# A change to a kernel

A Trainium2 kernel in raw Bass. Each change is traced through the code before it is run; then its result is given, and at the end why.

## The inputs

From the reference program:

~~~python
D_MODEL = 1024
BATCH = 1
SEQ = 1024
DEPTH = 2
N_EVEN = (DEPTH + 1) // 2
N_ODD = DEPTH // 2
NORM_EPS = 1e-6
A_HEADS = 4
A_DK = 128
A_DV = 128
A_WIDTH = A_HEADS * A_DK
A_CHUNK = 32
B_HEADS = 4
B_HD = 128
B_WIDTH = B_HEADS * B_HD
B_DILATIONS = ((128, 1), (512, 4), (2048, 16))
ROPE_THETA = 10000.0
IN_AB_WIDTH = 4 * A_WIDTH + 3 * B_WIDTH
MIX_WIDTH = A_WIDTH + B_WIDTH
C_GROUP = 16
C_GROUPS = D_MODEL // C_GROUP
C_STATE = 64
C_CHUNK = 128
C_MIN_NEG_RE = -1e-4
MEM_LEN = 256
X_HEADS = 4
X_HD = D_MODEL // X_HEADS
D_FF = -(-8 * D_MODEL // (3 * 256)) * 256
kernel_name = "hybrid_hgrn2_dilated_s5_block"
_drawn_inputs = setup_inputs
def setup_inputs(seed: int = 0) -> dict:
    key = jax.random.key(seed)
    ks = jax.random.split(key, 24)
    f32 = jnp.float32
    nrm = lambda k, shape, scale: jax.random.normal(k, shape, f32) * scale
    return {
        "x": nrm(ks[0], (BATCH, SEQ, D_MODEL), 1.0),
        "mem": nrm(ks[1], (BATCH, MEM_LEN, D_MODEL), 1.0),
        "norm_w": 1.0 + nrm(ks[2], (DEPTH, 6, D_MODEL), 0.05),
        "mem_norm_w": 1.0 + nrm(ks[3], (DEPTH, D_MODEL), 0.05),
        "ab_w_in": nrm(ks[4], (N_EVEN, D_MODEL, IN_AB_WIDTH), D_MODEL ** -0.5),
        "ab_w_out": nrm(ks[5], (N_EVEN, MIX_WIDTH, D_MODEL), MIX_WIDTH ** -0.5),
        "hgrn_lb_logits": nrm(ks[6], (DEPTH + 1, A_WIDTH), 0.1),
        "hgrn_out_norm_w": 1.0 + nrm(ks[7], (N_EVEN, A_WIDTH), 0.05),
        "s5_lambda_re": -0.5 + nrm(ks[8], (N_ODD, C_GROUPS, C_STATE), 0.01),
        "s5_lambda_im": np.pi * jnp.arange(C_STATE, dtype=f32) + nrm(ks[9], (N_ODD, C_GROUPS, C_STATE), 0.01),
        "s5_log_dt": jax.random.uniform(ks[10], (N_ODD, C_GROUPS), f32, math.log(1e-3), math.log(1e-1)),
        "s5_b_re": nrm(ks[11], (N_ODD, C_GROUPS, C_STATE, C_GROUP), (2 * C_GROUP) ** -0.5),
        "s5_b_im": nrm(ks[12], (N_ODD, C_GROUPS, C_STATE, C_GROUP), (2 * C_GROUP) ** -0.5),
        "s5_c_re": nrm(ks[13], (N_ODD, C_GROUPS, C_GROUP, C_STATE), 2.0 ** -0.5),
        "s5_c_im": nrm(ks[14], (N_ODD, C_GROUPS, C_GROUP, C_STATE), 2.0 ** -0.5),
        "s5_d": nrm(ks[15], (N_ODD, D_MODEL), 1.0),
        "s5_w_glu": nrm(ks[16], (N_ODD, D_MODEL, 2 * D_MODEL), D_MODEL ** -0.5),
        "xattn_wq": nrm(ks[17], (DEPTH, D_MODEL, D_MODEL), D_MODEL ** -0.5),
        "xattn_wkv": nrm(ks[18], (DEPTH, D_MODEL, 2 * D_MODEL), D_MODEL ** -0.5),
        "xattn_wo": nrm(ks[19], (DEPTH, D_MODEL, D_MODEL), D_MODEL ** -0.5),
        "ffn_w_in": nrm(ks[20], (DEPTH, D_MODEL, 2 * D_FF), D_MODEL ** -0.5),
        "ffn_w_out": nrm(ks[21], (DEPTH, D_FF, D_MODEL), D_FF ** -0.5),
    }
def setup_inputs(seed=0):
    import zlib
    import numpy as np
    out = dict(_drawn_inputs(seed))
    spreads = {}
    factors = {}
    for name, (base, spread) in spreads.items():
        noise = np.random.default_rng([zlib.crc32(name.encode()), seed]).standard_normal(out[name].shape)
        drawn = base * np.exp(spread * noise) if base else spread * noise
        out[name] = __import__('jax').numpy.asarray(drawn.astype(out[name].dtype))
    for name, factor in factors.items():
        out[name] = (out[name] * factor).astype(out[name].dtype)
    return out
~~~

## The kernel

This version passes the check below. Parts that the changes do not touch are left out, as marked.

~~~python
from contextlib import ExitStack, contextmanager
import concourse.bass as bass
import numpy as np
from concourse import mybir
F32 = mybir.dt.float32
F32R = mybir.dt.float32r
ALU = mybir.AluOpType
ACT = mybir.ActivationFunctionType
AX = mybir.AxisListType.X
ds = bass.ds
P = 128
D = 1024
L = 1024
LAYERS = 2
KT = D // P
# ... lines 16 to 20 left out
HEADS = 4
# ... lines 22 to 25 left out
X_SCALE = 256 ** -0.5
# ... lines 27 to 38 left out
ONW = LBL + 3 * HEADS
SD = ONW + HEADS
# ... lines 41 to 50 left out
ALIASES = (("product", 2), ("w_split", 2), ("lin_out", 2), ("sum_out", 2), ("acc_sum", 2), ("x_taken", 2), ("y2_added", 2))
# ... lines 52 to 57 left out
class Counts:
# ... lines 59 to 63 left out
    def at(self, name, k=1):
        return self.c[name].next(k)
# ... lines 66 to 68 left out
    def repeat(self, n, **per):
        with self.eng.Fori(0, n) as i:
            for name, c in self.c.items():
                c.i, c.per, c.base = i, per.get(name, 0), c.n
            yield i
            for name, c in self.c.items():
                assert c.n - c.base == c.per, (name, c.n - c.base, c.per)
                c.i, c.n = None, c.base + c.per * n
def program(nc, t):
    with ExitStack() as ctx:
# ... lines 79 to 96 left out
        eps = place("eps", [P, 2], F32, 161 * KB + 640)
        lbt = place("lbt", [P, 8 * HEADS], F32, 161 * KB + 704)
# ... lines 99 to 106 left out
        zg = place("zg", [P, L], F32, 12 * KB)
        gk = place("gk", [P, L], F32, 16 * KB)
        gb = place("gb", [P, L], F32, 20 * KB)
        ge = place("ge", [P, L], F32, 24 * KB)
# ... lines 111 to 128 left out
        hp = place("hp", [P, HEADS, 3], F32, X0 + 1536 + 160)
# ... lines 130 to 172 left out
        bank = [ctx.enter_context(nc.psum_tensor(f"bank{i}", [P, 1024], F32)) for i in range(4)]
        lin = bank[0:2]
        wide = bank[2:4]
        names = ("par_in x_in con_in mem_in out_done w_load0 w_load1 w_hi_done w_ready w_used lin_free out_full "
                 "out_free setup lb_max lb_exp sq_done sq_free stat_full sqrt_done diag_done spread_full tmp_done rstd_m_done rstd_done x_done hi_done "
                 "h_ready v_step g_step f_exp f_sig f_kept f_log b_scan b_exp q_dec b_neg y_zero "
                 "k_inv b_left b_left_exp k_end g_exp a1_full a1_out ctr_full st_done ao_full "
                 "ao_out s_full s_max p_exp p_sum p_ready t_full t_out bo_full bo_out vt_full vt_out o_sq o_stat "
                 "o_root o_done rope_done s5_in s5_exp s5_mag s5_abs s5_trig s5_made s5_kept  x_sent ops_in ops_out0 ops_out1 x_back u_done u_out0 u_out1 u_in0 u_in1 wt_in0 wt_in1 wr_done dr_done m1_full m1a_out m1b_out x_full x_out pw_in d_in0 d_in1 k_full k_out t_in0 t_in1 yt_full yt_out scan_done y2_full y2_out y_sent0 y_sent1 yT_in0 yT_in1 g_in g_done sg_done glu_done m_hi_done m_ready silu_done hid_done hid_hi_done hid_ready")
# ... lines 182 to 198 left out
        def _(sp):
# ... lines 200 to 206 left out
            def load(parity, dst, src):
                sp.wait_ge(s.w_ready, w.at("w_ready"))
# ... lines 209 to 222 left out
            with w.repeat(HEADS, w_ready=8) as h:
                for j in range(7):
                    columns(j % 2, win, h * P + j * AW)
                w.skip("w_ready")
            wout = w_view("ab_w_out")
            with w.repeat(KT // 2, w_ready=2) as i:
                for j in range(2):
                    columns(j, wout, i * (2 * P) + j * P)
            for layer in range(LAYERS):
                wq, wkv, wo = w_view("xattn_wq", layer), w_view("xattn_wkv", layer), w_view("xattn_wo", layer)
                with w.repeat(HEADS, w_ready=6) as h:
# ... lines 234 to 239 left out
                with w.repeat(KT // 2, w_ready=2) as i:
# ... lines 241 to 252 left out
                with w.repeat(FC // 2, w_ready=12) as i:
# ... lines 254 to 281 left out
                with w.repeat(KT // 2 - 1, wr_done=2) as i:
# ... lines 283 to 302 left out
                with w.repeat(KT // 2 - 2, k_out=2) as i:
# ... lines 304 to 309 left out
                with w.repeat(KT // 2 - 1, dr_done=2) as i:
# ... lines 311 to 323 left out
                with w.repeat(KT - 1, w_ready=2) as i:
# ... lines 325 to 330 left out
        def _(act):
            w = Counts(act, sems)
            A = nc.scalar.activation
            def split(parity):
                act.wait_ge((s.w_load0, s.w_load1)[parity], w.at(f"w_load{parity}", 16))
                act.wait_ge(s.w_used, w.at("w_used"))
                A(w_hi[:, parity], w_raw[:, parity], ACT.Copy).then_inc(s.w_hi_done, 1)
            def factor(pre):
# ... lines 339 to 343 left out
                A(root8[:], wide[1][:, 0:KT], ACT.Sqrt, bias=eps[:, 0:1], scale=1.0 / D).then_inc(s.sqrt_done, 1)
                for lo_, hi_ in ((0, HALF), (HALF, L)):
                    act.wait_ge(s.spread_full, w.at("spread_full"))
                    ins = A(rstd[:, lo_:hi_], wide[0][:, lo_:hi_], ACT.Copy)
                ins.then_inc(s.rstd_done, 1)
            def prenorm(layer, which, k):
                A(h_hi[:, k], x[:, k], ACT.Copy, scale=nw(layer, which, k)).then_inc(s.hi_done, 1)
# ... lines 351 to 366 left out
            def out_projection():
                with w.repeat(KT // 2, product=2, w_used=2, w_load0=16, w_load1=16, sq_free=2) as i:
                    for j in range(2):
                        act.wait_ge(s.w_used, w.at("product"))
# ... lines 371 to 374 left out
                        split(j)
                w.skip("lin_out", KT)
            act.wait_ge(s.setup, w.at("setup"))
            act.wait_ge(s.par_in, w.at("par_in", 32))
            act.wait_ge(s.mem_in, w.at("mem_in", 16))
            A(m_sq[:], m_raw[:], ACT.Square).then_inc(s.sq_done, 1)
            act.wait_ge(s.sq_done, w.at("sq_done"))
            act.wait_ge(s.x_in, w.at("x_in", 16))
            for k in range(KT):
                prenorm(0, 0, k)
            act.wait_ge(s.stat_full, w.at("stat_full"))
            A(rstd_m[:], lin[1][:, 0:MEM], ACT.Sqrt, bias=eps[:, 0:1], scale=1.0 / D).then_inc(s.sqrt_done, 1)
            factor(True)
            act.wait_ge(s.lb_max, w.at("lb_max"))
            A(lbt[:, 4:16], lbt[:, 4:16], ACT.Exp).then_inc(s.lb_exp, 1)
            act.wait_ge(s.s5_in, w.at("s5_in", 32))
            A(sv[:, 0], sp_in[:, 2], ACT.Exp).then_inc(s.s5_exp, 1)
            act.wait_ge(s.s5_mag, w.at("s5_mag"))
            A(sv[:, 3], sv[:, 1], ACT.Exp).then_inc(s.s5_abs, 1)
            A(sv[:, 4], sv[:, 2], ACT.Abs).then_inc(s.s5_abs, 1)
            act.wait_ge(s.s5_abs, w.at("s5_abs", 2))
            A(sv[:, 5], sv[:, 2], ACT.Sin).then_inc(s.s5_trig, 1)
            A(sv[:, 6], sv[:, 4], ACT.Sin, scale=-1.0, bias=eps[:, 1:2]).then_inc(s.s5_trig, 1)
            split(0)
            split(1)
            with w.repeat(HEADS, product=8, w_used=8, w_load0=64, w_load1=48, lin_out=7, f_sig=1, f_kept=1, b_scan=1,
                          q_dec=1, b_left=1, vt_full=1, s_max=8, t_full=8, ao_full=8, bo_full=8,
                          ao_out=8, o_stat=1) as h:
                act.wait_ge(s.w_used, w.at("product"))
                split(0)
                act.wait_ge(s.w_used, w.at("product"))
                split(1)
                act.wait_ge(s.lin_free, w.at("lin_out", 2))
                A(zf[:], zf[:], ACT.Exp, scale=-1.0).then_inc(s.f_exp, 1)
                act.wait_ge(s.w_used, w.at("product"))
                split(0)
                act.wait_ge(s.f_sig, w.at("f_sig"))
                A(ge[:], zf[:], ACT.Ln).then_inc(s.f_log, 1)
                A(gk[:], zf[:], ACT.Copy, scale=-1.0, bias=1.0).then_inc(s.f_kept, 1)
                act.wait_ge(s.b_scan, w.at("b_scan"))
                A(ge[:], gb[:], ACT.Exp).then_inc(s.b_exp, 1)
                act.wait_ge(s.f_kept, w.at("f_kept"))
                A(zf[:], gb[:], ACT.Exp, scale=-1.0).then_inc(s.b_neg, 1)
                act.wait_ge(s.w_used, w.at("product"))
                split(1)
                act.wait_ge(s.q_dec, w.at("q_dec"))
                act.wait_ge(s.b_left, w.at("b_left"))
                A(ge[:], ge[:], ACT.Exp).then_inc(s.b_left_exp, 1)
                act.wait_ge(s.lin_free, w.at("lin_out", 2))
                A(gb[:], zg[:], ACT.Exp, scale=-1.0).then_inc(s.g_exp, 1)
                act.wait_ge(s.w_used, w.at("product"))
                split(0)
                w.skip("lin_out", 3)
                w.skip("w_used")
                act.wait_ge(s.w_used, w.at("product", 3))
                split(0)
                split(1)
                def a_out(T):
                    act.wait_ge(s.ao_full, w.at("ao_full"))
                    A(zi[:, T * P:(T + 1) * P], lin[1][:, 0:P], ACT.Copy).then_inc(s.ao_out, 1)
                def b_out(T):
                    act.wait_ge(s.bo_full, w.at("bo_full"))
                    A(y[:, ds(h + HEADS, 1), T * P:(T + 1) * P].rearrange("p k t -> p (k t)"),
                      lin[1][:, HALF:HALF + P], ACT.Copy).then_inc(s.bo_out, 1)
                def tile_out(T):
                    a_out(T)
                    act.wait_ge(s.t_full, w.at("t_full"))
                    A(probT[:, 0:T + 1].rearrange("p k q -> p (k q)"), wide[1][:, 0:(T + 1) * P],
                      ACT.Copy).then_inc(s.t_out, 1)
                    b_out(T)
                act.wait_ge(s.vt_full, w.at("vt_full"))
                A(vtok_b[:].rearrange("p k d -> p (k d)"), wide[1][:], ACT.Copy).then_inc(s.vt_out, 1)
                for T in range(KT):
                    W = (T + 1) * P
                    act.wait_ge(s.s_max, w.at("s_max"))
                    A(prob[:, T % 2, 0:W], prob[:, T % 2, 0:W], ACT.Exp, bias=stat[:, T % 2, 1:2], scale=B_SCALE,
                      accum_out=stat[:, T % 2, 2:3]).then_inc(s.p_exp, 1)
                    if T:
                        tile_out(T - 1)
                tile_out(KT - 1)
# ... lines 455 to 461 stand in the diff
            split_y()
            out_projection()
            boundary(0, 2)
            for layer in range(LAYERS):
                act.dma_start(m_raw[:], mem_d).then_inc(s.mem_in, 16)
                act.wait_ge(s.mem_in, w.at("mem_in", 16))
                for k in range(KT):
                    c = MNW + layer * KT + k
                    A(m_hi[:, k], m_raw[:, k], ACT.Copy, scale=par[:, c:c + 1]).then_inc(s.m_hi_done, 1)
                with w.repeat(HEADS, product=6, w_used=6, w_load0=48, w_load1=48, vt_full=1, s_max=4, t_full=4,
                              bo_full=4) as h:
                    for j in range(6):
                        act.wait_ge(s.w_used, w.at("product"))
                        split(j % 2)
                    act.wait_ge(s.vt_full, w.at("vt_full"))
                    A(xvt[:].rearrange("p k d -> p (k d)"), wide[0][:, 0:HALF], ACT.Copy).then_inc(s.vt_out, 1)
                    def softmax(p):
                        act.wait_ge(s.s_max, w.at("s_max"))
                        for i in range(2):
                            c = (p % 2) * HALF + i * MEM
                            ins = A(xp[:, p % 2, i], wide[0][:, c:c + MEM], ACT.Exp, bias=xstat[:, p % 2, 1, i:i + 1],
                                    scale=X_SCALE, accum_out=xstat[:, p % 2, 2, i:i + 1])
                        ins.then_inc(s.p_exp, 1)
                    def transposed(p):
                        act.wait_ge(s.t_full, w.at("t_full"))
                        A(xpT[p // 2][:, :, (p % 2) * MEM:(p % 2 + 1) * MEM],
                          wide[1][:, (p % 2) * HALF:(p % 2 + 1) * HALF].rearrange("p (k q) -> p k q", k=2),
                          ACT.Copy).then_inc(s.t_out, 1)
                    def output(half):
                        for j in range(2):
                            act.wait_ge(s.bo_full, w.at("bo_full"))
                            A(y[:, ds(h * 2 + j, 1), half * HALF:(half + 1) * HALF].rearrange("p k t -> p (k t)"),
                              lin[half][:, j * HALF:(j + 1) * HALF], ACT.Copy).then_inc(s.bo_out, 1)
                    softmax(0)
                    softmax(1)
                    for p in range(2):
                        transposed(p)
                        softmax(p + 2)
                    output(0)
                    transposed(2)
                    transposed(3)
                    output(1)
                w.skip("lin_out", 6 * HEADS)
                act.wait_ge(s.bo_out, w.at("bo_out", 4 * HEADS))
                split_y()
                out_projection()
                boundary(layer, 4)
                def up(c):
                    for j in range(2):
                        act.wait_ge(s.w_used, w.at("product"))
                        split(0)
                        act.wait_ge(s.lin_free, w.at("lin_out"))
                        A(f_act[:], gate[:], ACT.Silu).then_inc(s.silu_done, 1)
                        act.wait_ge(s.w_used, w.at("product"))
                        w.skip("lin_out")
                        split(1)
                        act.wait_ge(s.hid_done, w.at("hid_done"))
                        A(hid_hi[:, 2 * (c % 2) + j], f_act[:], ACT.Copy).then_inc(s.hid_hi_done, 1)
                def down(c, last):
                    for j in range(2):
                        act.wait_ge(s.w_used, w.at("product"))
                        if not last:
                            split(j)
                        if c == FC - 1:
                            for n in range(4 * j, 4 * j + 4):
                                act.wait_ge(s.out_free, w.at("sum_out"))
                                act.wait_ge(s.sq_free, w.at("sq_free"))
                                A(sq[:, n % 2], y[:, n], ACT.Square).then_inc(s.sq_done, 1)
                        else:
                            w.skip("sum_out", 4)
                up(0)
                with w.repeat(FC // 2, product=12, w_used=12, w_load0=96, w_load1=96, lin_out=8, hid_done=4,
                              sum_out=16):
                    up(1)
                    down(0, False)
                    up(0)
                    down(1, False)
                down(FC - 1, layer == LAYERS - 1)
                if layer == LAYERS - 1:
# ... lines 541 to 543 left out
                with w.repeat(KT // 2, m1_full=4):
# ... lines 545 to 549 left out
                A(kpad[:, :, 0:7 * GC], ident[0:16, 0:112].unsqueeze(1).to_broadcast([16, 8, 112]), ACT.Copy,
                  scale=0.0)
# ... lines 552 to 559 left out
                def toeplitz(b, k):
                    act.wait_ge(s.yt_full, w.at("yt_full"))
                    A(ub[:, :, ds(k * 8, 8)], wide[b][:].rearrange("p (g t j) -> p t g j", g=8, t=2),
# ... lines 563 to 565 left out
                with w.repeat(KT // 2 - 1, k_full=2, t_in0=128, t_in1=128, yt_full=2) as i:
# ... lines 567 to 582 left out
                with w.repeat(KT // 2, product=4, w_used=4, w_load0=32, w_load1=32, glu_done=2, sq_free=2) as i:
                    for b in range(2):
                        act.wait_ge(s.w_used, w.at("product"))
                        split(0)
                        act.wait_ge(s.w_used, w.at("product"))
# ... lines 588 to 596 left out
        def _(dve):
            w = Counts(dve, sems)
            V = nc.vector
            def step(ins):
                ins.then_inc(s.v_step, 1)
                dve.wait_ge(s.v_step, w.at("v_step"))
            def split(parity):
                dve.wait_ge(s.w_hi_done, w.at("w_hi_done"))
                V.tensor_tensor(w_lo[:, parity], w_raw[:, parity], w_hi[:, parity].bitcast(F32),
                                ALU.subtract).then_inc(s.w_ready, 1)
            def factor():
                dve.wait_ge(s.sqrt_done, w.at("sqrt_done"))
                step(V.reciprocal(root8[:], root8[:]))
# ... lines 610 to 613 left out
            def low(src, k, scale=None):
                dve.wait_ge(s.hi_done, w.at("hi_done"))
                if scale is None:
                    V.tensor_tensor(h_lo[:, k], src[:, k], h_hi[:, k].bitcast(F32), ALU.subtract).then_inc(s.h_ready, 1)
                else:
                    V.scalar_tensor_tensor(h_lo[:, k], src[:, k], scale, h_hi[:, k].bitcast(F32), ALU.mult,
# ... lines 620 to 622 left out
            def boundary(layer, post, nlayer, pre, blocked=False):
                factor()
                w.skip("rstd_done")
                for k in range(KT):
                    dve.wait_ge(s.tmp_done, w.at("tmp_done"))
                    xk_, tk = x[:, k], tmp[:, k % 2]
                    if blocked:
                        xk_, tk = xk_.rearrange("p (j s) -> p j s", s=SB), natural(tk)
                    V.scalar_tensor_tensor(xk_, tk, nw(layer, post, k), xk_, ALU.mult,
                                           ALU.add).then_inc(s.x_done, 1)
                    if pre is not None and k:
                        low(x, k - 1, nw(nlayer, pre, k - 1))
                w.skip("x_done", KT)
                if pre is not None:
                    low(x, KT - 1, nw(nlayer, pre, KT - 1))
                    factor()
                    dve.wait_ge(s.rstd_done, w.at("rstd_done"))
            def split_y():
                for k in range(KT):
                    low(y, k)
            def out_projection():
                with w.repeat(KT // 2, w_hi_done=2):
                    for j in range(2):
                        split(j)
                w.skip("lin_out", KT)
                w.skip("product", KT)
            V.memset(ones[:], 1.0)
            V.memset(eps[:, 1:2], float(np.pi / 2))
            V.memset(eps[:, 0:1], EPS).then_inc(s.setup, 1)
            dve.wait_ge(s.par_in, w.at("par_in", 32))
            lg = par[:, LBL:LBL + 3 * HEADS]
            step(V.tensor_tensor(lbt[:, 0:4], lg[:, 0:4], lg[:, 4:8], ALU.max))
            step(V.tensor_tensor(lbt[:, 0:4], lbt[:, 0:4], lg[:, 8:12], ALU.max))
            V.tensor_tensor(lbt[:, 4:16].rearrange("p (r h) -> p r h", r=3), lg.rearrange("p (r h) -> p r h", r=3),
                            lbt[:, 0:4].unsqueeze(1).to_broadcast([P, 3, 4]), ALU.subtract).then_inc(s.lb_max, 1)
            dve.wait_ge(s.x_in, w.at("x_in", 16))
            for k in range(KT):
                low(x, k, nw(0, 0, k))
            dve.wait_ge(s.sqrt_done, w.at("sqrt_done"))
            V.reciprocal(rstd_m[:], rstd_m[:]).then_inc(s.rstd_m_done, 1)
            dve.wait_ge(s.rstd_m_done, w.at("rstd_m_done"))
            factor()
            dve.wait_ge(s.rstd_done, w.at("rstd_done"))
            dve.wait_ge(s.lb_exp, w.at("lb_exp"))
            step(V.tensor_tensor(lbt[:, 16:20], lbt[:, 4:8], lbt[:, 8:12], ALU.add))
            step(V.tensor_tensor(lbt[:, 16:20], lbt[:, 16:20], lbt[:, 12:16], ALU.add))
            step(V.reciprocal(lbt[:, 20:24], lbt[:, 16:20]))
            step(V.tensor_tensor(hp[:, :, 0], lbt[:, 4:8], lbt[:, 20:24], ALU.mult))
            step(V.tensor_scalar(hp[:, :, 1], hp[:, :, 0], -1.0, 1.0, ALU.mult, ALU.add))
            step(V.tensor_copy(hp[:, :, 2], par[:, ONW:ONW + HEADS]))
            dve.wait_ge(s.s5_in, w.at("s5_in", 32))
            dve.wait_ge(s.s5_exp, w.at("s5_exp"))
            step(V.tensor_scalar(sv[:, 7], sp_in[:, 0], -1e-4, None, ALU.min))
            V.tensor_tensor(sv[:, 1], sv[:, 0], sv[:, 7], ALU.mult)
            step(V.tensor_tensor(sv[:, 2], sv[:, 0], sp_in[:, 1], ALU.mult))
            step(V.tensor_scalar(sv[:, 12], sv[:, 2], 1.0 / TWO_PI, None, ALU.mult))
            step(V.tensor_scalar(sv[:, 12], sv[:, 12], ROUND, None, ALU.add))
            step(V.tensor_scalar(sv[:, 12], sv[:, 12], -ROUND, None, ALU.add))
            for part in TURN:
                step(V.scalar_tensor_tensor(sv[:, 2], sv[:, 12], -part, sv[:, 2], ALU.mult, ALU.add))
            V.tensor_scalar(sv[:, 2], sv[:, 2], PI_IN, -PI_IN, ALU.min, ALU.max).then_inc(s.s5_mag, 1)
            dve.wait_ge(s.s5_trig, w.at("s5_trig", 2))
            step(V.tensor_tensor(sv[:, 8], sv[:, 3], sv[:, 6], ALU.mult))
            step(V.tensor_tensor(sv[:, 13], sv[:, 3], sv[:, 5], ALU.mult))
            step(V.tensor_scalar(sv[:, 9], sv[:, 13], sgn[:, 0:1], None, ALU.mult))
            step(V.tensor_scalar(sv[:, 14], sv[:, 8], -1.0, None, ALU.add))
            step(V.tensor_tensor(sv[:, 0], sv[:, 7], sv[:, 7], ALU.mult))
            step(V.tensor_tensor(sv[:, 1], sp_in[:, 1], sp_in[:, 1], ALU.mult))
            step(V.tensor_tensor(sv[:, 0], sv[:, 0], sv[:, 1], ALU.add))
            step(V.reciprocal(sv[:, 0], sv[:, 0]))
            step(V.tensor_tensor(sv[:, 1], sv[:, 14], sv[:, 7], ALU.mult))
            step(V.tensor_tensor(sv[:, 2], sv[:, 13], sp_in[:, 1], ALU.mult))
            step(V.tensor_tensor(sv[:, 1], sv[:, 1], sv[:, 2], ALU.add))
            step(V.tensor_tensor(sv[:, 10], sv[:, 1], sv[:, 0], ALU.mult))
            step(V.tensor_tensor(sv[:, 1], sv[:, 13], sv[:, 7], ALU.mult))
            step(V.tensor_tensor(sv[:, 2], sv[:, 14], sp_in[:, 1], ALU.mult))
            step(V.tensor_tensor(sv[:, 1], sv[:, 1], sv[:, 2], ALU.subtract))
            step(V.tensor_tensor(sv[:, 1], sv[:, 1], sv[:, 0], ALU.mult))
            V.tensor_scalar(sv[:, 11], sv[:, 1], sgn[:, 0:1], None, ALU.mult).then_inc(s.s5_made, 1)
            dve.wait_ge(s.con_in, w.at("con_in", 96))
            V.tensor_tensor(cosr[:], cosr[:], rstd[:], ALU.mult)
            V.tensor_tensor(sinr[:], sinr[:], rstd[:], ALU.mult)
# ... lines 705 to 711 stand in the diff
                V.tensor_tensor(zq[:], lin[0][:], rstd[:], ALU.mult).then_inc(s.lin_free, 1)
                split(0)
                dve.wait_ge(s.w_used, w.at("product"))
                V.tensor_tensor(zf[:], lin[1][:], rstd[:], ALU.mult).then_inc(s.lin_free, 1)
                split(1)
                dve.wait_ge(s.f_exp, w.at("f_exp"))
                step(V.tensor_scalar(zf[:], zf[:], 1.0, None, ALU.add))
                step(V.reciprocal(zf[:], zf[:]))
                V.tensor_scalar(zf[:], zf[:], cur[:, 1:2], cur[:, 0:1], ALU.mult, ALU.add).then_inc(s.f_sig, 1)
                dve.wait_ge(s.w_used, w.at("product"))
                V.tensor_tensor(zi[:], lin[0][:], rstd[:], ALU.mult).then_inc(s.lin_free, 1)
                split(0)
                dve.wait_ge(s.f_log, w.at("f_log"))
                V.tensor_tensor_scan(gb[:], first[:], ge[:], 0.0, ALU.mult, ALU.add).then_inc(s.b_scan, 1)
                dve.wait_ge(s.b_exp, w.at("b_exp"))
                V.tensor_copy(dec[:], ge[:].rearrange("p (c t) -> p c t", t=CH)[:, :, CH - 1])
                V.tensor_tensor(zq[:], zq[:], ge[:], ALU.mult).then_inc(s.q_dec, 1)
                dve.wait_ge(s.w_used, w.at("product"))
                V.tensor_tensor(zg[:], lin[1][:], rstd[:], ALU.mult).then_inc(s.lin_free, 1)
# ... lines 731 to 741 stand in the diff
                    dve.wait_ge(s.lin_free, w.at("lin_out", (5, 1)[j]))
                    V.tensor_tensor(dst[:], dst[:], prob[:, 0], ALU.add).then_inc(s.rope_done, 1)
# ... lines 744 to 754 stand in the diff
                for T in range(KT):
                    W = (T + 1) * P
                    dve.wait_ge(s.a1_full, w.at("a1_full"))
                    if T >= 2:
                        dve.wait_ge(s.ao_full, w.at("ao_full"))
                    dve.wait_ge(s.s_full, w.at("s_full"))
                    V.tensor_copy(vtok[:, T % 2], lin[0][:, P:2 * P])
                    V.copy_predicated(scm[:, T % 2], causal[:].bitcast(mybir.dt.uint32), lin[0][:, 0:P])
                    V.tensor_tensor(vblk, lin[0][:, P:2 * P].unsqueeze(1).to_broadcast([P, 4, P]),
                                    blk[:].unsqueeze(2).to_broadcast([P, 4, P]), ALU.mult)
                    V.tensor_copy(ktok[:], lin[0][:, 2 * P:3 * P]).then_inc(s.a1_out, 1)
                    step(V.tensor_tensor_reduce(prob[:, T % 2, 0:W], wide[0][:, 0:W], logc[:, L - W:L], 1.0, -3e38,
                                                ALU.add, ALU.max, stat[:, T % 2, 0:1]))
                    V.tensor_scalar(stat[:, T % 2, 1:2], stat[:, T % 2, 0:1], -B_SCALE, None, ALU.mult).then_inc(s.s_max, 1)
                    dve.wait_ge(s.ctr_full, w.at("ctr_full"))
                    for c in range(4):
                        n = 4 * T + c
                        ins = V.scalar_tensor_tensor(states[:, (n + 1) % 8], states[:, n % 8], dec[:, n:n + 1],
                                                     lin[0][:, HALF + c * P:HALF + (c + 1) * P], ALU.mult, ALU.add)
                        if c < 3:
                            step(ins)
                        else:
                            ins.then_inc(s.st_done, 1)
                            dve.wait_ge(s.st_done, w.at("st_done"))
                    dve.wait_ge(s.p_exp, w.at("p_exp"))
# ... lines 780 to 785 stand in the diff
                                       ALU.mult, ALU.mult).then_inc(s.o_done, 1)
                dve.wait_ge(s.o_done, w.at("o_done"))
            dve.wait_ge(s.bo_out, w.at("bo_out", KT * HEADS))
            split_y()
            out_projection()
            dve.wait_ge(s.x_in, w.at("x_in", 16))
            boundary(0, 1, 0, 2)
            for layer in range(LAYERS):
                for k in range(KT):
                    dve.wait_ge(s.m_hi_done, w.at("m_hi_done"))
                    c = MNW + layer * KT + k
                    V.scalar_tensor_tensor(m_lo[:, k], m_raw[:, k], par[:, c:c + 1], m_hi[:, k].bitcast(F32),
                                           ALU.mult, ALU.subtract).then_inc(s.m_ready, 1)
                with w.repeat(HEADS, product=6, w_hi_done=6, s_full=4, p_exp=4, v_step=4):
                    for j in range(6):
                        dve.wait_ge(s.w_used, w.at("product"))
                        if j < 2:
                            V.tensor_tensor(xq[:, j], lin[j][:], rstd[:], ALU.mult).then_inc(s.lin_free, 1)
                        else:
                            V.tensor_tensor((xk, xv)[j // 4][:, j % 2], lin[j % 2][:, 0:MEM], rstd_m[:],
                                            ALU.mult).then_inc(s.lin_free, 1)
                        split(j % 2)
                    def largest(p):
                        dve.wait_ge(s.s_full, w.at("s_full"))
                        step(V.tensor_reduce(xstat[:, p % 2, 0],
                                             wide[0][:, (p % 2) * HALF:(p % 2 + 1) * HALF].rearrange("p (i m) -> p i m", i=2),
                                             AX, ALU.max))
                        V.tensor_scalar(xstat[:, p % 2, 1], xstat[:, p % 2, 0], -X_SCALE, None,
                                        ALU.mult).then_inc(s.s_max, 1)
                    largest(0)
                    largest(1)
                    for p in range(4):
                        dve.wait_ge(s.p_exp, w.at("p_exp"))
                        V.reciprocal(xstat[:, p % 2, 3], xstat[:, p % 2, 2]).then_inc(s.p_sum, 1)
                        if p < 2:
                            largest(p + 2)
                w.skip("lin_out", 6 * HEADS)
                dve.wait_ge(s.bo_out, w.at("bo_out", 4 * HEADS))
                split_y()
                out_projection()
                boundary(layer, 3, layer, 4)
                def up(c):
                    for j in range(2):
                        dve.wait_ge(s.w_used, w.at("product"))
                        V.tensor_tensor(gate[:], lin[0][:], rstd[:], ALU.mult).then_inc(s.lin_free, 1)
                        w.skip("lin_out")
                        split(0)
                        dve.wait_ge(s.w_used, w.at("product"))
                        dve.wait_ge(s.silu_done, w.at("silu_done"))
                        V.tensor_tensor(gate[:], lin[1][:], rstd[:], ALU.mult).then_inc(s.lin_free, 1)
                        dve.wait_ge(s.lin_free, w.at("lin_out"))
                        V.tensor_tensor(f_act[:], f_act[:], gate[:], ALU.mult).then_inc(s.hid_done, 1)
                        split(1)
                        dve.wait_ge(s.hid_hi_done, w.at("hid_hi_done"))
                        V.tensor_tensor(hid_lo[:, 2 * (c % 2) + j], f_act[:], hid_hi[:, 2 * (c % 2) + j].bitcast(F32),
                                        ALU.subtract).then_inc(s.hid_ready, 1)
                def down(c, last):
                    for j in range(2):
                        for n in range(4 * j, 4 * j + 4):
                            if n % 4 == 3:
                                dve.wait_ge(s.w_used, w.at("product"))
                            else:
                                dve.wait_ge(s.out_full, w.at("out_full"))
                            V.tensor_tensor(y[:, n], y[:, n], wide[n % 2][:], ALU.add).then_inc(s.out_free, 1)
                        if not last:
                            split(j)
                dve.wait_ge(s.y_zero, w.at("y_zero"))
                up(0)
                with w.repeat(FC // 2, product=12, w_hi_done=12, out_full=12, silu_done=4, hid_hi_done=4, lin_out=8):
                    up(1)
                    down(0, False)
                    up(0)
                    down(1, False)
                down(FC - 1, layer == LAYERS - 1)
                if layer == 0:
                    dve.wait_ge(s.x_back, w.at("x_back", 16))
                boundary(layer, 5, None, None)
                if layer == LAYERS - 1:
                    continue
                factor()
# ... lines 866 to 873 left out
                def keep_inputs(b, g0):
                    dve.wait_ge(s.x_full, w.at("x_full"))
                    for dst, src, o in ((0, 0, 1), (0, 64, 0), (64, 0, 0)):
                        n = P if o == 1 else 64
                        ins = V.tensor_copy(hs[dst:dst + n, o, ds(g0, 8)].rearrange("p g j -> p (g j)"),
                                            wide[b][src:src + n, 0:HALF])
                    ins.then_inc(s.x_out, 1)
                operator(0)
                with w.repeat(KT // 2 - 1, m1_full=4, x_full=2) as i:
# ... lines 883 to 892 left out
                with w.repeat((NB - 1) // UNROLL, v_step=4 * UNROLL) as i:
                    for n in range(UNROLL):
                        prev = hs[:, :, :, ds(i * UNROLL + n, 1)].rearrange("p o g j -> p o (g j)")
                        here = hs[:, :, :, ds(i * UNROLL + n + 1, 1)].rearrange("p o g j -> p o (g j)")
                        V.tensor_tensor(sc1[:], ar_b[:].unsqueeze(1).to_broadcast([P, 2, GR]), prev,
                                        ALU.mult).then_inc(s.v_step, 1)
                        V.tensor_tensor(sc2[:, ::-1], sai_b[:], prev, ALU.mult).then_inc(s.v_step, 1)
                        dve.wait_ge(s.v_step, w.at("v_step"))
                        V.tensor_tensor(sc1[:], sc1[:], here, ALU.add).then_inc(s.v_step, 1)
                        dve.wait_ge(s.v_step, w.at("v_step", 2))
                        step(V.tensor_tensor(here, sc1[:], sc2[:], ALU.add))
                dve.sem_inc(s.scan_done, 1)
                dve.wait_ge(s.yt_out, w.at("yt_out", KT))
                with w.repeat(KT // 2, y2_full=2) as i:
                    for b in range(2):
                        dve.wait_ge(s.y2_full, w.at("y2_full"))
                        v = ub[:, :, ds(i * 16 + 8 * b, 8), 1:NB]
                        V.tensor_tensor(v, wide[b][:].rearrange("p (t g j) -> p t g j", t=2, g=8)[:, :, :, 1:NB], v,
                                        ALU.add).then_inc(s.y2_out, 1)
                for half in range(2):
                    tiles_ = range(half * KT // 2, (half + 1) * KT // 2)
                    dve.wait_ge((s.yT_in0, s.yT_in1)[half], 16)
                    for k in tiles_:
                        V.scalar_tensor_tensor(yT[:, k], y[:, k], par[:, SD + k:SD + k + 1], yT[:, k], ALU.mult,
                                               ALU.add).then_inc(s.g_in, 1)
                    for k in tiles_:
                        low(y, k)
                with w.repeat(KT // 2, w_hi_done=4, sg_done=2, glu_done=2, product=4) as i:
                    for b in range(2):
                        dve.wait_ge(s.w_used, w.at("product"))
                        split(0)
                        dve.wait_ge(s.w_used, w.at("product"))
# ... lines 925 to 928 left out
                        dve.sem_inc(s.lin_free, 2)
# ... lines 930 to 933 left out
        def _(pool):
            w = Counts(pool, sems)
            G = nc.gpsimd
            def sum_squares():
                for k in range(KT):
# ... lines 939 to 941 left out
                    else:
                        G.tensor_tensor(acc[:], acc[:], sq[:, k % 2], ALU.add).then_inc(s.sq_free, 1)
# ... lines 944 to 955 left out
            def step(ins):
                ins.then_inc(s.g_step, 1)
                pool.wait_ge(s.g_step, w.at("g_step"))
            def operators():
# ... lines 960 to 968 left out
                for own, sign in ((0, ALU.add), (1, ALU.subtract)):
# ... lines 970 to 975 left out
                def one(src, dst, dram, at, b, advance=True):
# ... lines 977 to 984 left out
                    step(G.tensor_tensor(dst[b][:], dst[b][:], o_tmp[:], ALU.add))
# ... lines 986 to 989 left out
                    if advance:
                        step(G.tensor_tensor(pw[:, 1], pt[:, 2], pt[:, 3], ALU.add))
# ... lines 992 to 994 left out
                with w.repeat(SB // 2 - 1, g_step=6, ops_out0=16, ops_out1=16) as i:
# ... lines 996 to 1008 left out
                with w.repeat(SB // 2 - 1, g_step=6, ops_out0=16, ops_out1=16) as i:
# ... lines 1010 to 1021 left out
            with w.repeat(HEADS, b_neg=1, q_dec=1, b_left_exp=1, p_sum=8):
# ... lines 1023 to 1025 left out
                b3 = gb[:].rearrange("p (c t) -> p c t", t=CH)
                G.tensor_tensor(ge[:].rearrange("p (c t) -> p c t", t=CH), b3[:, :, CH - 1:CH].to_broadcast([P, NCH, CH]),
                                b3, ALU.subtract).then_inc(s.b_left, 1)
                pool.wait_ge(s.b_left_exp, w.at("b_left_exp"))
                G.tensor_tensor(gk[:], gk[:], ge[:], ALU.mult).then_inc(s.k_end, 1)
# ... lines 1031 to 1037 left out
            for layer in range(LAYERS):
                with w.repeat(HEADS, p_sum=4):
# ... lines 1040 to 1050 left out
                if layer + 1 < LAYERS:
# ... lines 1052 to 1056 left out
                    with w.repeat(KT // 2, wt_in0=16, wt_in1=16, m1_full=4):
# ... lines 1058 to 1067 left out
                    with w.repeat(KT // 2 - 1, d_in0=16, d_in1=16, y2_full=2):
# ... lines 1069 to 1075 left out
        def _(pe):
            w = Counts(pe, sems)
            MM = nc.tensor.matmul
            for sem in (s.w_used, s.w_ready, s.lin_free, s.out_free, s.sq_free, s.x_out, s.y2_out):
                pe.sem_inc(sem, 2)
# ... lines 1081 to 1086 left out
            def linear(parity, a_h, a_l, spans=TOK, used=1, ahead=None):
                pe.wait_ge(s.w_ready, w.at("w_split"))
# ... lines 1089 to 1095 left out
            def token_sums(src, first, last):
                for T in range(KT):
                    ins = MM(wide[1][:, T:T + 1], src[:, T * P:(T + 1) * P], ones[:, 0:1], start=first and T == 0,
                             stop=last and T == KT - 1)
                return ins
            def spread():
                for lo_, hi_ in TOK:
                    pe.wait_ge(s.diag_done, w.at("diag_done"))
                    MM(wide[0][:, lo_:hi_], ones[:], acc[:, lo_:hi_], start=True, stop=True).then_inc(s.spread_full, 1)
# ... lines 1105 to 1124 left out
            def out_projection():
                linear(0, h_hi, h_lo, ahead=arriving)
                linear(1, h_hi, h_lo)
                with w.repeat(KT // 2 - 1, w_split=2, lin_free=2):
# ... lines 1129 to 1141 left out
            with w.repeat(HEADS, w_split=8, lin_free=7, lin_out=7, q_dec=1, k_inv=1, k_end=1, rope_done=2, vt_out=1,
                          a1_out=8, s_max=8, st_done=8, ao_out=8, bo_out=8, t_out=8, p_ready=8, o_sq=1, o_root=0):
# ... lines 1144 to 1150 left out
                def a_tile(T):
# ... lines 1152 to 1154 left out
                    nc.tensor.transpose(lin[0][:, 2 * P:3 * P], gk[:, c], ident[:]).then_inc(s.a1_full, 1)
                def b_scores(T):
# ... lines 1157 to 1159 left out
                    for lo_ in range(0, W, HALF):
                        hi_ = min(W, lo_ + HALF)
                        ins = MM(wide[0][:, lo_:hi_], bq[:, T * P:(T + 1) * P], bk[:, lo_:hi_], start=True, stop=True)
# ... lines 1163 to 1180 left out
                def b_transposes(T):
# ... lines 1182 to 1184 left out
                    for k in range(T + 1):
                        ins = nc.tensor.transpose(wide[1][:, k * P:(k + 1) * P], prob[:, T % 2, k * P:(k + 1) * P], ident[:])
                    ins.then_inc(s.t_full, 1)
                for T in range(KT + 1):
# ... lines 1189 to 1194 left out
                    else:
                        for k in range(KT):
                            ins = nc.tensor.transpose(wide[1][:, k * P:(k + 1) * P], prob[:, 1, k * P:(k + 1) * P], ident[:])
# ... lines 1198 to 1206 left out
                for lo_, hi_ in TOK:
                    ins = MM(wide[0][:, lo_:hi_], ones[:], ge[:, lo_:hi_], start=True, stop=True)
# ... lines 1209 to 1213 left out
            for layer in range(LAYERS):
                def attention_turn(first):
# ... lines 1216 to 1226 left out
                    for k in range(2):
                        for j in range(2):
                            c = (2 * k + j) * P
                            ins = nc.tensor.transpose(wide[0][:, c:c + P], xv[:, j, k * P:(k + 1) * P], ident[:])
                    ins.then_inc(s.vt_full, 1)
                    pe.wait_ge(s.vt_out, w.at("vt_out"))
                    def scores(p):
                        if p >= 2:
                            pe.wait_ge(s.p_exp, w.at("p_exp"))
                        for i in range(2):
                            c, q = (p % 2) * HALF + i * MEM, 2 * p + i
                            for j in range(2):
                                ins = MM(wide[0][:, c:c + MEM], xq[:, j, q * P:(q + 1) * P], xk[:, j], start=j == 0, stop=j == 1)
                        ins.then_inc(s.s_full, 1)
                    def transposes(p):
                        pe.wait_ge(s.p_ready, w.at("p_ready"))
                        for k in range(2):
                            for i in range(2):
                                c = (p % 2) * HALF + (2 * k + i) * P
                                ins = nc.tensor.transpose(wide[1][:, c:c + P], xp[:, p % 2, i, k * P:(k + 1) * P], ident[:])
# ... lines 1247 to 1266 left out
                with w.repeat(HEADS - 1, w_split=6, lin_free=6, lin_out=6, vt_out=1, p_exp=4, p_ready=4, t_out=4, bo_out=4):
# ... lines 1268 to 1276 left out
                def down(c):
                    pe.wait_ge(s.hid_ready, w.at("hid_ready", 2))
                    for j in range(2):
                        pe.wait_ge(s.w_ready, w.at("w_split"))
                        for n in range(4):
                            pe.wait_ge(s.out_free, w.at("out_free"))
                            for k in range(2):
                                m = n * P
                                t_ = 2 * (c % 2) + k
                                ins = passes(wide[n % 2], col2(w_hi, j)[:, k, m:m + P], col2(w_lo, j)[:, k, m:m + P],
# ... lines 1287 to 1289 left out
                with w.repeat(FC // 2, w_split=12, lin_free=8, hid_ready=4, out_free=16):
# ... lines 1291 to 1312 left out
                def inputs(b, g0, last=False):
# ... lines 1314 to 1318 left out
                    for g in range(8):
                        for t2 in range(2):
                            ins = MM(wide[b][:, g * NB:(g + 1) * NB], m1[:, b, t2, g], u_dyn(t2, g0 + g),
# ... lines 1322 to 1325 left out
                with w.repeat(KT // 4, wr_done=2, m1a_out=2, m1b_out=2, x_out=2) as i:
# ... lines 1327 to 1338 left out
                def toeplitz(b, k8):
                    pe.wait_ge((s.t_in0, s.t_in1)[b], w.at(f"t_in{b}", 128))
                    for g in range(8):
                        c = g * 2 * NB
                        MM(wide[b][:, c:c + 2 * NB], tz[b][:, g, 0:P],
                           ub[:, :, ds(k8 + g, 1)].rearrange("p t g j -> p t (g j)"), start=True, stop=False)
                        ins = MM(wide[b][:, c + NB:c + 2 * NB], tz[b][:, g, P:2 * P], u_dyn(0, k8 + g), start=False,
# ... lines 1346 to 1350 left out
                with w.repeat(KT // 2 - 1, d_in0=32, d_in1=32, t_in0=128, t_in1=128, yt_out=2, k_out=2) as i:
# ... lines 1352 to 1361 left out
                with w.repeat(KT // 2, dr_done=2, y2_out=2) as i:
                    for b in range(2):
                        pe.wait_ge(s.dr_done, w.at("dr_done"))
                        pe.wait_ge(s.y2_out, w.at("y2_out"))
                        for t2 in range(2):
                            for g in range(8):
                                c = t2 * HALF + g * NB
                                ins = MM(wide[b][:, c + 1:c + NB], dr[b][:, g, 8 * t2:8 * t2 + 8].rearrange("p n c -> p (n c)"),
# ... lines 1370 to 1374 left out
                with w.repeat(KT - 1, w_split=2, lin_free=2):
# ... lines 1376 to 1426 left out
~~~

## The check

Each version is built for the chip and then run in the instruction-level simulator with its race detector on. The run must end, and the outputs must be finite and agree with the reference within bounds. A version can fail by a data race, a semaphore race, a deadlock, NaN or inf, wrong values, a read of memory that it has not written, or a refusal by the build. The simulator fills memory that was never written with NaN and refuses most reads of bytes that still belong to an earlier tile. The race detector takes semaphore waits and drains, with what follows from them, as order. Queue order serves between TensorE's matmuls and transposes, except in the row-tile case below; on another engine it does not order a compute instruction's write after an earlier compute instruction's read, whatever the distance. It also counts as data races, when nothing orders them, two engines on one PSUM bank and 32-partition quadrant, reads included; two matmuls from different row tiles of one tiling mode into one bank and quadrant; and two Pool instructions in which different Q7 cores both read or both write the same 16 partitions, the cores being counted from each operand's start partition. A wait on an engine's compute instruction covers its earlier compute instructions. Most reads of SBUF or PSUM bytes last written under another tensor's name are refused, padding included.

## Change 1, to the kernel above

~~~diff
--- before.py
+++ after.py
@@ -455,7 +455,7 @@
                 act.wait_ge(s.ao_out, w.at("ao_out", 8))
                 A(ge[:], zi[:], ACT.Square).then_inc(s.o_sq, 1)
                 act.wait_ge(s.o_stat, w.at("o_stat"))
-                A(gb[:], wide[0][:], ACT.Sqrt, bias=eps[:, 0:1], scale=1.0 / P).then_inc(s.o_root, 1)
+                A(ge[:], wide[0][:], ACT.Sqrt, bias=eps[:, 0:1], scale=1.0 / P).then_inc(s.o_root, 1)
             act.wait_ge(s.o_done, w.at("o_done", HEADS))
             act.dma_start(x[:], xv_d).then_inc(s.x_in, 16)
             act.wait_ge(s.bo_out, w.at("bo_out", KT * HEADS))
@@ -705,7 +705,7 @@
             step(V.memset(scm[:], 0.0))
             split(0)
             split(1)
-            with w.repeat(HEADS, product=8, w_hi_done=7, v_step=9 + 4 * KT, f_exp=1, f_log=1, b_exp=1, g_exp=1, a1_full=8,
+            with w.repeat(HEADS, product=8, w_hi_done=7, v_step=7 + 4 * KT, f_exp=1, f_log=1, b_exp=1, g_exp=1, a1_full=8,
                           ctr_full=8, s_full=8, p_exp=8, ao_full=8, o_root=1, st_done=8, rope_done=2, lin_out=7, o_done=1) as h:
                 step(V.tensor_copy(cur[:], hp[:, ds(h, 1)].rearrange("p a b -> p (a b)")))
                 dve.wait_ge(s.w_used, w.at("product"))
@@ -731,11 +731,6 @@
                 split(1)
                 for j, dst in ((0, bq), (1, bk)):
                     dve.wait_ge(s.w_used, w.at("product"))
-                    if j:
-                        dve.wait_ge(s.g_exp, w.at("g_exp"))
-                        step(V.tensor_scalar(gb[:], gb[:], 1.0, None, ALU.add))
-                        step(V.reciprocal(gb[:], gb[:]))
-                        step(V.tensor_tensor(zg[:], zg[:], gb[:], ALU.mult))
                     V.tensor_tensor(dst[:], lin[j][:], cosr[:], ALU.mult)
                     V.tensor_tensor(prob[0:64, 0], lin[j][64:128, :], sinr[64:128, :], ALU.mult)
                     V.tensor_tensor(prob[64:128, 0], lin[j][0:64, :], sinr[0:64, :], ALU.mult).then_inc(s.lin_free, 1)
@@ -744,11 +739,11 @@
                     dve.wait_ge(s.rope_done, w.at("rope_done"))
                     if j == 0:
                         split(0)
+                        dve.sem_inc(s.w_ready, 1)
                 dve.wait_ge(s.w_used, w.at("product"))
                 V.tensor_tensor(prob[:, 1], lin[0][:], rstd[:], ALU.mult).then_inc(s.lin_free, 1)
                 dve.wait_ge(s.lin_free, w.at("lin_out"))
                 w.skip("product")
-                dve.sem_inc(s.w_ready, 1)
                 split(0)
                 split(1)
                 step(V.memset(states[:, 0], 0.0))
@@ -780,6 +775,8 @@
                     V.reciprocal(stat[:, T % 2, 3:4], stat[:, T % 2, 2:3]).then_inc(s.p_sum, 1)
                 dve.wait_ge(s.ao_full, w.at("ao_full", 2))
                 dve.wait_ge(s.o_root, w.at("o_root"))
+                dve.wait_ge(s.g_exp, w.at("g_exp"))
+                step(V.scalar_tensor_tensor(gb[:], gb[:], 1.0, ge[:], ALU.add, ALU.mult))
                 step(V.reciprocal(gb[:], gb[:]))
                 step(V.tensor_tensor(gb[:], gb[:], zi[:], ALU.mult))
                 V.scalar_tensor_tensor(y[:, ds(h, 1)].rearrange("p k t -> p (k t)"), gb[:], cur[:, 2:3], zg[:],
~~~

### Trace

1. The hunks in order.
 - ACT `o_root`: the `Sqrt` of `wide[0]` now writes `ge`, not `gb`.
 - DVE `repeat` constant: `v_step` goes from `9 + 4*KT` to `7 + 4*KT`.
 - DVE rope loop, j = 1: the `g_exp` wait and three steps on `gb` and `zg` are removed.
 - DVE `sem_inc(s.w_ready, 1)` moves from after the third `lin_out` wait to directly behind `split(0)` at j = 0.
 - DVE end of head: a `g_exp` wait is added, with one stepped `scalar_tensor_tensor` on `gb` and `ge`.

2. Does `ge` still hold data someone needs when the `Sqrt` writes it? ACT wrote it with `A(ge[:], zi[:], ACT.Square).then_inc(s.o_sq, 1)`. PE reads it with `MM(wide[0][:, lo_:hi_], ones[:], ge[:, lo_:hi_], ...)`. ACT then waits on `o_stat`; PE's increment of it stands in lines left out, but the `Sqrt` reads that product, so the wait has to follow the matmuls. Input and output lie in different memories. In the next head ACT writes `ge` (Ln) after `f_sig`, which DVE raises after its `o_done` wait, so the new DVE read of `ge` is over by then.

3. The `v_step` count. Steps left per head: `cur` copy 1, `zf` add and reciprocal 2, `states` memset 1, the new `scalar_tensor_tensor` 1, reciprocal 1, product with `zi` 1. That is 7. Each T adds one reduce and three state steps, 4 * 8 = 32. The total of 39 equals `7 + 4 * KT`, so the assertion holds. `g_exp=1` and `o_root=1` are each consumed once.

4. Does `gb` survive from `g_exp` to the end of the head? ACT writes it with `A(gb[:], zg[:], ACT.Exp, scale=-1.0)`, after waiting on `b_left`, which closes Pool's reads. No later printed line of the head writes `gb` before the new step. After the new step, the reciprocal and the product with `zi`, the next write is the following head's scan on DVE, behind `o_done`. What `vblk` is a view of stands in lines left out; no printed line places it in `gb`.

5. Is the formula the same? Before: `zg / (1 + e) * zi / root * cur2`, with e = exp(-zg). Now `gb = (gb + 1) * ge`, its reciprocal, times `zi`, then with `cur[:, 2:3]` and `zg`. These are equal up to rounding. For drawn inputs e remains moderate, so no overflow is expected. Both tensor inputs are full 128-partition SBUF tiles, starting in the same quadrant.

6. Did the removed `g_exp` wait order anything else? What follows it on DVE writes `bk` and `prob` from `lin[1]`, gated by `product`. ACT reads `zg` for the exponential; DVE's next write of `zg` is in the next head, after the new `g_exp` wait. This closes.

7. The moved increment: first the protocol. PE adds 2 to `w_ready` at the start. SP's load n waits for one more each time, so (counted from 0) it needs n - 1 increments from DVE: the split of load n - 2 must be over before `w_raw[:, n % 2]` is overwritten. PE's `linear` waits on the same semaphore through `w_split`. A head has 7 loads and one virtual slot, 8 counts.

8. First head by hand. Before the loop, `split(0)` and `split(1)` serve loads 0 and 1, bringing the semaphore to 4. The splits after products 0 to 3 serve loads 2 to 5, bringing it to 8. The split at j = 0 serves load 6 and should give 9; the virtual increment gives 10. Next-head loads 0 and 1 give 11 and 12. The sequence of values is as before, since no other increment lay between the old and new places. Later heads shift all values by 8.

9. Is the virtual increment allowed this early? It releases `w_raw[:, 1]` for the second load of the next head. The last reader of that parity is the split of load 5, on DVE before the j = 0 `rope_done` wait, so that wait covers it. In meaning the slot is free.

10. Does 9 still mean that load 6 is split? The new neighbours are `V.tensor_tensor(w_lo[:, 0], w_raw[:, 0], ...).then_inc(s.w_ready, 1)` and, with no wait between, `dve.sem_inc(s.w_ready, 1)`. The first increment fires when a vector instruction over a whole weight tile completes. The second is a semaphore operation without a datapath instruction. The Trainium skill's PSUM page states that such sequencer instructions wait only for earlier ones to be dispatched, and that an increment on one is no completion signal. So the semaphore can go from 8 to 9 through `sem_inc` while the split is still running.

11. Who waits for 9? PE's linear of load 6 needs that split, whose `w_lo[:, 0]` may be unfinished. SP's first load of the next head, index 8, needs 7 DVE increments plus the initial 2, also 9; its DMA would overwrite `w_raw[:, 0]` during the split's read. Both waits can be met by either increment.

12. Could another wait order the pair? `split` itself waits only on `w_hi_done`, before its instruction. The `rope_done` wait stands before the split; the next `product` wait and j = 1's `rope_done` stand after the increment. In the old place j = 1's `rope_done` wait, on a later DVE instruction, and the `lin_out` wait covered the split, so 9 came from the split alone. The other printed `sem_inc(s.scan_done, 1)` follows a stepped instruction, so its predecessor is waited for.

13. Do the paired `v_step` increments in the scan speak against this? There both come from vector instructions in one FIFO, finishing in order. Here one side is a sequencer operation, so that order does not carry over.

14. Could it deadlock? Each head still gives 8 increments, and the new `g_exp` wait has its increment issued before ACT's attention tiles. No cycle appears.

15. Weighing: the arithmetic, counts and buffer lifetimes of the gate change close. The early `w_ready` increment is unordered with the split's own increment of the same semaphore, and waits in PE and SP depend on which came. The semaphore race is met first, from the first head on; the data races on `w_lo` and `w_raw` follow from it. The remaining doubt is whether the detector treats `sem_inc` as following the engine's earlier instruction. The forecast is a semaphore race.

Verdict before the run: it fails with a semaphore race (chance of passing: 30 in 100).

### Result

The version failed with a semaphore race.

~~~text
SemaphoreRace: SP (I-11195) waits for semaphore $108 w_ready >= 9, which can be met by DVE (I-2660) (incremented it to 8), DVE (I-2677) (incremented it to 9) and also by DVE (I-2660) (incremented it to 8), DVE (I-2678) (incremented it to 10): on hardware the wait may pass after either.
~~~

## Trying a fix

Step 10 of the trace found this. I-2677 is the split's increment to 9 and I-2678 the moved `dve.sem_inc(s.w_ready, 1)`. SP's `w_ready >= 9` can count either. The repair puts the increment behind the `rope_done` wait at j = 1, which covers the split.

~~~diff
--- before.py
+++ after.py
@@ -740,4 +740,5 @@
                     if j == 0:
                         split(0)
+                    else:
                         dve.sem_inc(s.w_ready, 1)
                 dve.wait_ge(s.w_used, w.at("product"))
~~~

At j = 1 the `rope_done` wait is on a vector instruction after `split(0)`, so 9 comes from the split and 10 only later. The head still adds 8 to `w_ready`, and parity 1 is already free. The increment stays earlier than before the change. The remaining risk is hidden behind the race: `vblk` has no printed place, and if it lies in `gb` the kept gate exponential is lost. A pass is likelier. Chance of passing: 77 in 100.

The patched version passed the check.

The pass confirms that waiting for the j = 1 `rope_done` before the bare increment removes the reported race. It also settles the doubt about `vblk` as far as the simulator's check goes; the patched version was not run on a chip. The patch cures the fault: the program now has an order that it lacked. It gives up only the increment's place at j = 0 and keeps the gate rewrite. `dve.sem_inc(s.w_ready, 1)` directly behind the whole j loop would serve as well.

## Why change 1 failed

The Trainium skill's PSUM page gives the rule: a sequencer instruction waits only until earlier ones are dispatched, so its increment is no completion signal. Before the change, j = 1's `rope_done` wait and the `lin_out` wait stood between the split and the bare increment.

A chip could be harmed: SP's load could overwrite `w_raw[:, 0]` while the subtract reads it, or PE could take an unfinished `w_lo[:, 0]`. Not run on a chip.

The trace in hindsight. The forecast was right. Step 10 decided it; steps 11 and 12, on the waiters and the missing cover, hold with it.

The recounts hold: 7 + 32 = 39 for `v_step`, 8 after the split of load 5, and 7 + 2 = 9 for SP's load with index 8. Step 12's "other printed" passes over `dve.sem_inc(s.lin_free, 2)`, on which nothing here rests.

Steps 2 and 4 leaned on left-out lines, for the `o_stat` increment and for `vblk`. The result settles step 15's doubt whether the detector treats `sem_inc` as following the earlier instruction: it does not. The pass of the patched version, which keeps the `ge` and `gb` rewrite, agrees with steps 2 to 6 in the simulator.

To carry over. When a bare semaphore increment is moved next to an engine instruction that increments the same semaphore, and some wait needs the instruction's increment but not the bare one, check that the bare increment is ordered after the instruction, by a wait that covers it or a drain, or after the wait that needs it; the engine's queue order does not make the instruction's increment land first.
